# A change to a kernel

A Trainium2 kernel in raw Bass. Each change is traced through the code before it is run; then its result is given, and at the end why.

## The inputs

From the reference program:

~~~python
D_MODEL = 1024
BATCH = 1
SEQ = 512
DEPTH = 1
HEAD_DIM = 128
MIX_WIDTH = D_MODEL
GDN_WIDTH = MIX_WIDTH // 2
RET_WIDTH = MIX_WIDTH - GDN_WIDTH
GDN_HEADS = GDN_WIDTH // HEAD_DIM
RET_HEADS = RET_WIDTH // HEAD_DIM
SHORT_CONV = 4
FFN_CONV = 3
D_FF = ((8 * D_MODEL // 3 + 255) // 256) * 256
CHUNK = 64
RET_ROPE_BASE = 10000.0
EPS = 1e-6
IN_SPLITS = (GDN_WIDTH, GDN_WIDTH, GDN_WIDTH, GDN_WIDTH, GDN_HEADS, GDN_HEADS,
             RET_WIDTH, RET_WIDTH, RET_WIDTH, RET_WIDTH)
IN_COLS = 4 * GDN_WIDTH + 2 * GDN_HEADS + 4 * RET_WIDTH
DEPTH_2 = 2
HEAD_DIM_2 = 64
Q_HEADS = 8
KV_HEADS = 2
GROUP = Q_HEADS // KV_HEADS
ATTN_WIDTH = Q_HEADS * HEAD_DIM_2
KV_WIDTH = KV_HEADS * HEAD_DIM_2
WINDOW = 128
BLOCK = 128
POOL_WIDTH = D_MODEL - ATTN_WIDTH
POOL_WINDOWS = (2, 4, 8, 16)
POOL_GROUPS = len(POOL_WINDOWS)
POOL_GC = POOL_WIDTH // POOL_GROUPS
EVEN_IN = ATTN_WIDTH + 2 * KV_WIDTH + ATTN_WIDTH + POOL_WIDTH + POOL_WIDTH
CONV_WIDTH = D_MODEL
CONV_K = 31
def setup_inputs(seed=0):
    out = dict(first_inputs(seed))
    for name, value in second_inputs(seed + 1).items():
        if name != "x":
            out[name + "_2"] = value
    return out
def setup_inputs(seed=0):
    import zlib
    import numpy as np
    out = dict(_drawn_inputs(seed))
    spreads = {}
    factors = {'gdn_norm_w': 4.504, 'mlp_norm_w': 2.939, 'a_sinks_2': 3.802, 'c_ln_b_2': 4.766}
    for name, (base, spread) in spreads.items():
        noise = np.random.default_rng([zlib.crc32(name.encode()), seed]).standard_normal(out[name].shape)
        drawn = base * np.exp(spread * noise) if base else spread * noise
        out[name] = __import__('jax').numpy.asarray(drawn.astype(out[name].dtype))
    for name, factor in factors.items():
        out[name] = (out[name] * factor).astype(out[name].dtype)
    return out
~~~

## The kernel

This version passes the check below. Parts that the changes do not touch are left out, as marked.

~~~python
import math
from contextlib import ExitStack
import numpy as np
import concourse.bass as bass
from concourse import mybir
P = 128
S = 512
D = 1024
KT = D // P
NB = S // P
H = 4
GW = H * P
IN_COLS = 8 * GW + 2 * H
DFF = 2816
FT = DFF // P
EPS = 1e-6
EXP_SET = 0
LN_EXP_SET = 6
SQRT_SET = 3
SILU_SET = 18
EVEN_IN = 2304
QH = 8
HD2 = 64
CK = 31
NEG = -1e30
F32 = mybir.dt.float32
F32R = mybir.dt.float32r
ACT = mybir.ActivationFunctionType
ALU = mybir.AluOpType
AX = mybir.AxisListType
MUL, ADD, SUB = ALU.mult, ALU.add, ALU.subtract
VECS = [("attn_norm_w", 8), ("mlp_norm_w", 8), ("final_norm_w", 8), ("pre0", 8), ("pre1", 8),
# ... lines 33 to 38 left out
NVEC = _n
U1, U2, U3, U4, U5, U6, U7, U8 = 0, 32, 40, 84, 108, 126, 134, 158
UNITS = 166
M1, M2, M3, M4, M5, M6, M7, M8 = 0, 32, 40, 84, 92, 110, 118, 142
PAIRS = UNITS // 2
FILL = {1: 0, 2: 1, 3: 2, 5: 3, 6: 4, 7: 5, 8: 6}
PE_TAPS = [4, 5, 5, 6, 6, 6, 7, 7]
REST_BANK = [4, 5, 7, 6]
RET_GAP = [19, 20, 23, 24]
QUADS = (U1, U2, U5, U6, U7)
SPLIT_AT = [3, 5, 7]
SUM_AT = [U7 + n for n in (13, 15, 18, 21, 22, 23)]
POOL_SQUARES = 5
SHIFTED_BY_DVE = 3
WIDE = (12, U8, U8 + 4)
def unit_half(n):
    for q in QUADS:
        if 0 <= n - 2 * q < 8:
            return q + (n - 2 * q) % 4, (n - 2 * q) // 4
    return n // 2, n % 2
def halves_when_done(u):
    for q in QUADS:
        if 0 <= u - q < 4:
            return 2 * q + 5 + u - q
    for q in WIDE:
        if 0 <= u - q < 4:
            return 2 * q + 8
    return 2 * u + 2
def wide(u):
    return any(0 <= u - q < 4 for q in WIDE)
def split_when_free(p):
    return 4 * p - 2 if 2 * (p - 2) in QUADS else 4 * (p - 1)
def loads_before(p):
    n = 0
    for q in range(p % 2, p + 1, 2):
        n += 3 if U6 <= 2 * q < U7 else 2
    return n
def build(nc, a, const, out, x_t):
    ctx = ExitStack()
    with ctx:
        base = (nc.sbuf_base + 31) // 32 * 32
        def at(name, shape, dt, off):
            return nc.alloc_sbuf_tensor_at(name, shape, dt, offset=base + off)
        def sem(name):
            return ctx.enter_context(nc.semaphore(name))
        RAW = at("raw", [P, 2, KT, 256], F32, 0)
        WH = at("w_hi", [P, 4, 4, P], F32R, 16384)
        WL = at("w_lo", [P, 4, 4, P], F32R, 24576)
        XA = at("x_a", [P, KT, 2, S], F32R, 32768)
        AR = 65536
        G = 204800
        IDENT = at("ident", [P, P], F32, G)
        ONES = at("ones", [P, P], F32, G + 512)
        RSTD = at("rstd", [P, S], F32, G + 1024)
        ACC = at("acc", [P, S], F32, G + 3072)
        VEC = at("vec", [P, NVEC], F32, G + 5120)
        GCW = at("gdn_conv", [P, 4, 12], F32, G + 5120 + 352)
        MCW = at("mlp_conv", [P, 3, 44], F32, G + 5664)
        DCW = at("dw_conv", [P, CK, KT], F32, G + 6208)
        RCOL = at("rstd_col", [P, NB], F32, G + 7200)
        CB = at("const_bias", [P, 4], F32, G + 7232)
        KQ = at("kq", [P, H, 2, S], F32, AR)
        ROWS = at("rows", [P, 6, P], F32, AR)
        V = at("v", [P, H, S], F32, AR + 16384)
        RV = at("ret_v", [P, H, NB, P], F32, AR + 24576)
        XTOK = at("x_tok", [P, NB, D], F32, AR + 32768)
        XT = at("x_t", [P, KT, S], F32, AR + 16384)
        GT = at("gates", [P, 8, S], F32, AR + 32768)
        M = at("m", [P, NB * H, P], F32, AR + 32768)
        T = at("t", [P, NB * H, P], F32, AR + 40960)
        TT = at("tt", [P, NB * H, P], F32, AR + 49152)
        QKT = at("qkt", [P, NB * H, P], F32, AR + 57344)
        R4 = at("r4", [P, H, S], F32, AR + 57344)
        EB = at("eb", [P, NB * H, P], F32, AR + 65536)
        SQ4 = at("sq4", [P, H, S], F32, AR + 65536)
        XZ = at("xz", [P, NB, H, P], F32, AR + 73728)
        LB = at("lb", [P, NB * H, P], F32, AR + 73728)
        RR = at("rr", [P, H, S], F32, AR + 73728)
        VB = at("vb", [P, H, P], F32, AR + 81920)
        KB = at("kb", [P, H, P], F32, AR + 83968)
        KD = at("kd", [P, H, P], F32, AR + 86016)
        NW = at("nw", [P, H, P], F32, AR + 88064)
        UU = at("uu", [P, H, P], F32, AR + 90112)
        QD = at("qd", [P, H, P], F32, AR + 92160)
        ST8 = at("state", [P, H, P], F32, AR + 94208)
        CS = at("cos_sin", [P, 2, S], F32, AR + 96256)
        DR = at("ret_decay", [P, H, S], F32, AR + 100352)
        RQ = at("rq", [P, 2, S], F32, AR + 108544)
        RK = at("rk", [P, 2, S], F32, AR + 112640)
        RS = at("ret_s", [P, 2, S], F32, AR + 116736)
        PAD = at("pad", [P, 2, S + 4], F32, AR + 120832)
        SC = at("scratch", [P, 4, S], F32, AR + 124960)
        MASK = at("masks", [P, 3 * P + 6 * 64], F32, AR + 133152)
        AB = at("ab", [8, S], F32, AR + 136224)
        ABR = at("ab_raw", [P, KT, 8], F32, AR + 138272)
        SM = at("small", [P, 12, 16], F32, G + 7264)
        ABH = at("ab_hi", [P, KT, 8], F32R, AR + 116736)
        ABL = at("ab_lo", [P, KT, 8], F32R, AR + 116736 + 256)
        ABT = SM[:, 0:2, :].rearrange("p a b -> p (a b)").rearrange("p (c e) -> p c e", e=8)
        UPPER = MASK[:, 0:P]
        LOWER = MASK[:, P:2 * P]
        PAIRM = MASK[:, 2 * P:3 * P]
        GG = SM[:, 2, :]
        BETA = SM[:, 3, :]
        GC = SM[:, 4, :]
        EGC = SM[:, 5, :]
        BEN = SM[:, 6, :]
        KDC = SM[:, 7, :]
        SPR = SM[:, 8, :]
        SPM = SM[:, 9, :]
        SPB = SM[:, 10, :]
        ALD = SM[:, 11, 0:8]
        RES = at("res", [P, KT, S], F32, AR)
        XB = at("x_b", [P, KT, 2, S], F32R, AR + 16384)
        ACTS = at("mlp_act", [P, FT, 2, S], F32R, AR + 49152)
        XT2 = at("x_t2", [P, KT, S], F32, AR + 96256)
        SQ2 = at("sq2", [P, 2, S], F32, AR + 69632)
        PADF = at("pad_f", [P, 4, S + 4], F32, 32768)
        CF = at("conv_f", [P, 4, S], F32, 32768 + 8256)
        PRODF = at("prod_f", [P, 2, S], F32, 32768 + 16448)
        SQ4B = at("sq4b", [P, 2, S], F32, 32768 + 20544)
        A3 = AR + 49152
        QS = at("q_s", [P, 4, S], F32, A3)
        KS = at("k_s", [P, S], F32, A3 + 8192)
        VS = at("v_s", [P, NB, P], F32, A3 + 10240)
        GA = at("ga", [P, 4, S], F32, A3 + 12288)
        GB = at("gb", [P, 4, S], F32, A3 + 20480)
        PL = at("pooled", [P, 4, S], F32, A3 + 28672)
        ALI = at("alibi", [P, QH, 256], F32, A3 + 36864)
        SB = at("scores", [P, 2, 4, 256], F32, A3 + 45056)
        PTS = at("probs_t", [P, 4, 2, P], F32, A3 + 53248)
        MIXF = at("mix_f", [P, 8, S], F32, A3 + 57344)
        PW = at("pool_w", [P, 4, P], F32, A3 + 73728)
        UPD = at("u_pad", [P, 3, S + 16], F32, A3 + 75776)
        ITAB = at("inv_cnt", [P, 4, 16], F32, A3 + 82112)
        AS = at("att_small", [P, 8, 8], F32, A3 + 82368)
        SINK = at("sink", [P, QH], F32, A3 + 82624)
        SQ3 = at("sq3", [P, 2, S], F32, A3 + 82656)
        Y = at("y", [P, KT, S], F32, A3 + 57344)
        YT = at("y_t", [P, 2, S], F32, A3 + 75776)
        GPW = S + CK - 1
        GLU = at("glu", [P, KT, GPW], F32, A3)
        CV = at("conv", [P, KT, S], F32, A3 + 17344)
        GT3 = at("gate3", [P, KT, S], F32, A3 + 57344)
        DG = at("tap_diag", [P, sum(PE_TAPS), P], F32, AR + 16384)
        ABUF = at("a_buf", [P, 4, S], F32, A3 + 41920)
        CT = at("c_t", [P, 2, S], F32, A3 + 50112)
        REST = at("x_by_token", [P, NB, D], F32, A3)
        YTOK = at("y_by_token", [P, NB, D], F32, A3 + 57344)
        WPOST = at("post_w", [P, D], F32, A3 + 75776)
        PS = ctx.enter_context(nc.psum_tensor("ps", [P, 8, S], F32))
        MX = PS[:, 4:8, :]
        MEAN = ABUF[:, 0, :]
        OFF = ABUF[:, 3, :]
# ... lines 193 to 253 left out
        def f32(ap):
            return ap.bitcast(F32)
        def vec(name, k=0):
            c = VEC_AT[name] + k
            return VEC[:, c:c + 1]
        @block.sync
        def _(sp):
            def rows(w, r0, n, c0):
                return w[r0:r0 + n * P, bass.ds(c0, 256)].rearrange("(k p) c -> p k c", p=P)
            def free_slot(p):
                sp.wait_ge(w_lo, split_when_free(p))
            def wide_pair(p, w, r0, c0):
                for k in (0, 2):
                    sp.dma_start(RAW[:, p % 2, 2 * k:2 * k + 4, :].rearrange("p (k t) c -> p k (t c)", t=2),
                                 w[r0 + k * P:r0 + (k + 2) * P, c0:c0 + 512]
                                 .rearrange("(k p) c -> p k c", p=P)).then_inc(raw_in[p % 2], 16)
            def pair(p, slot, w, c0, r0=0, n=8):
                m = n // 2
                for k0, kn in ((0, m), (m, n - m)):
                    sp.dma_start(RAW[:, slot, k0:k0 + kn, :], rows(w, r0 + k0 * P, kn, c0)) \
                        .then_inc(raw_in[slot], 16)
# ... lines 275 to 310 left out
            R = 4 * GW + 8
# ... lines 312 to 399 left out
        def half_k(n):
            u = unit_half(n)[0]
            return 3 if U4 <= u < U5 and ((u - U4) // 2) % 3 == 2 else 4
        def by_heads(n):
            u = unit_half(n)[0]
            return U5 <= u < U5 + 4 or U5 + 6 <= u < U5 + 10
        def raw_half(n):
            kn = half_k(n)
            u, hf = unit_half(n)
            if wide(u):
                return RAW[:, (u // 2) % 2, 2 * (n % 4):2 * (n % 4) + 2, :].rearrange("p k (t c) -> p (k t) c", t=2)
            r = RAW[:, (u // 2) % 2, kn * hf:kn * hf + kn, :]
            t = u % 2
            if by_heads(n):
                return r.rearrange("p k (v t d) -> p k v t d", v=2, t=2)[:, :, :, t, :]
            return r[:, :, t * P:(t + 1) * P]
        def ring_half(w, n):
            w = w[:, n % 4, 0:half_k(n), :]
            return w.rearrange("p k (v d) -> p k v d", v=2) if by_heads(n) else w
        @block.gpsimd
        def _(gp):
            def split_lo(n, later=0):
                gp.wait_ge(w_hi, later + n + 1)
                nc.gpsimd.tensor_tensor(ring_half(WL, n), raw_half(n), f32(ring_half(WH, n)), SUB) \
                    .then_inc(w_lo, 1)
            def unit(u):
                split_lo(2 * u)
                split_lo(2 * u + 1)
            def zero(level, c):
                x = XZ[:, c, :, :].rearrange("p h (b two s) -> p h b two s", two=2, s=2 << level)
                nc.gpsimd.memset(x[:, :, :, 0, :], 0.0).then_inc(xz_ready, 1)
            nc.gpsimd.memset(ONES[:, :], 1.0).then_inc(ones_ready, 1)
            nc.gpsimd.memset(CB[:, 0:1], EPS).then_inc(ones_ready, 1)
            nc.gpsimd.memset(CB[:, 1:2], math.log(P ** -0.5)).then_inc(ones_ready, 1)
            nc.gpsimd.memset(CB[:, 2:3], 1.0).then_inc(ones_ready, 1)
            nc.gpsimd.memset(PAD[:, :, 0:3], 0.0).then_inc(ones_ready, 1)
            def add_squares(st, k0, k1, squares):
                if k0 == 0 and st > 0:
                    gp.wait_ge(rstd_ready, st)
                for k in range(k0, k1):
                    gp.wait_ge(sq_ready, 8 * st + k + 1)
                    if k == 0:
                        nc.gpsimd.tensor_copy(ACC[:, :], squares[:, 0, :]).then_inc(acc_done, 1)
                    else:
                        gp.wait_ge(acc_done, 8 * st + k)
                        nc.gpsimd.tensor_tensor(ACC[:, :], ACC[:, :], squares[:, k % 2, :], ADD) \
                            .then_inc(acc_done, 1)
# ... lines 447 to 478 left out
            def scale(n):
                if n == 0:
                    gp.wait_ge(rstd_ready, 6)
                gp.wait_ge(bank_free, M7 + n + 1)
                t = ABUF[:, n % 4, :] if n < 16 else GT3[:, n - 16, :]
                nc.gpsimd.tensor_tensor(t, t, RSTD[:, :], MUL).then_inc(scaled, 1)
# ... lines 485 to 534 left out
            def table(n):
                nc.scalar.add_instruction(mybir.InstLoadActFuncSet(
                    name=nc.get_next_instruction_name(), act_func_set_id=n,
                    engine=mybir.EngineType.Activation, ins=[], outs=[]))
            def step(ins):
                steps[0] += 1
                ins.then_inc(achain, 1)
                act.wait_ge(achain, steps[0])
            def split_hi(n, i=None):
                p = unit_half(n)[0] // 2
                if n >= UNITS * 2:
                    return
                if i is None:
                    act.wait_ge(raw_in[p % 2], 16 * loads_before(p))
                    if n >= 4:
                        act.wait_ge(half_done, n - 3)
                else:
                    act.wait_ge(raw_in[p % 2], i * 32 + 16 * loads_before(p))
                    act.wait_ge(half_done, i * 8 + n - 3)
                nc.scalar.activation(ring_half(WH, n), raw_half(n), ACT.Copy).then_inc(w_hi, 1)
            def splits(u):
                if u not in QUADS and u - 1 not in QUADS:
                    split_hi(2 * u + 3)
                if u not in QUADS and u + 1 not in QUADS:
                    split_hi(2 * u + 4)
            def operand_hi(src, dst, scale):
                nc.scalar.activation(dst, src, ACT.Copy, scale=scale).then_inc(op_hi, 1)
            def square(st, k, src, dst):
                if k >= 2:
                    act.wait_ge(acc_done, 8 * st + k - 1)
                nc.scalar.activation(dst, src, ACT.Square).then_inc(sq_ready, 1)
            def stat(st):
                table(LN_EXP_SET)
                act.wait_ge(stat_filled, st + 1)
                step(nc.scalar.activation(RSTD[:, :], PS[:, 7, :], ACT.Ln, bias=CB[:, 0:1], scale=1.0 / D))
                nc.scalar.activation(RSTD[:, :], RSTD[:, :], ACT.Exp, scale=-0.5).then_inc(rstd_ready, 1)
# ... lines 571 to 581 left out
            def tile_silu(u):
                act.wait_ge(conv_ready, u + 1)
                d = KQ[:, u % 4, u // 4, :] if u < 8 else V[:, u - 8, :]
                nc.scalar.activation(d, d, ACT.Silu).then_inc(silu_done, 1)
            def values(c):
                act.wait_ge(tok_filled, 2 * c + 2)
                for h in range(H):
                    nc.scalar.activation(VB[:, h, :], PS[:, 5, h * P:(h + 1) * P], ACT.Copy,
                                         scale=BETA[:, 4 * c + h:4 * c + h + 1]).then_inc(tokv_ready, 1)
            def new_values(c):
                act.wait_ge(u_filled, c + 1)
                nc.scalar.activation(UU[:, :, :], PS[:, 7, :].rearrange("p (h v) -> p h v", h=H), ACT.Copy) \
                    .then_inc(u_ready, 1)
            def outputs(c):
                act.wait_ge(so_filled, 2 * c + 1)
                nc.scalar.activation(KQ[:, :, 1, c * P:(c + 1) * P],
                                     PS[:, 6, :].rearrange("p (h i) -> p h i", h=H), ACT.Copy) \
                    .then_inc(o_ready, 1)
            def weights_t(c):
                act.wait_ge(nw_filled, c)
                nc.scalar.activation(NW[:, :, :], PS[:, 6, :].rearrange("p (h c) -> p h c", h=H), ACT.Copy) \
                    .then_inc(nw_ready, 1)
            def ret_out(h):
                act.wait_ge(ro_filled, h + 1)
                nc.scalar.activation(RV[:, h, :, :].rearrange("p b i -> p (b i)"), PS[:, 6, :], ACT.Copy) \
                    .then_inc(ro_ready, 1)
            def ret_norm(r):
                table(LN_EXP_SET)
                act.wait_ge(rssq_filled, r + 1)
                rr = RR[:, 2 * r:2 * r + 2, :]
                step(nc.scalar.activation(rr, MX[:, 0:2, :], ACT.Ln, bias=CB[:, 0:1], scale=1.0 / P))
                nc.scalar.activation(rr, rr, ACT.Exp, scale=-0.5).then_inc(rr_ready, 1)
            def ret_operand(h):
                act.wait_ge(op_src, 8 + h + 1)
                operand_hi(RV[:, h, :, :].rearrange("p b i -> p (b i)"), XA[:, h, 0, :], 1.0)
# ... lines 617 to 712 left out
            def from_residual(k):
                act.wait_ge(bank_free, M2 + k + 1)
                operand_hi(RES[:, k, :], XB[:, k, 0, :], vec("mlp_norm_w", k))
                square(1, k, RES[:, k, :], SQ2[:, k % 2, :])
# ... lines 717 to 751 left out
            def probs(j):
                act.wait_ge(sc_ready, j + 1)
                lo = P if j < 2 else 0
                for t in range(4):
                    nc.scalar.activation(SB[:, j % 2, t, lo:256], SB[:, j % 2, t, lo:256], ACT.Exp,
                                         bias=AS[:, 1, t:t + 1], accum_out=AS[:, 2, t:t + 1]) \
                        .then_inc(p_exp, 1)
                nc.scalar.activation(AS[:, 3, 0:4], AS[:, 3, 0:4], ACT.Exp).then_inc(p_exp, 1)
# ... lines 760 to 823 left out
            def activate(n):
                if n < 16 and n % 2 == 0:
                    return
                act.wait_ge(scaled, n + 1)
                if n < 16:
                    t = ABUF[:, n % 4, :]
                    nc.scalar.activation(t, t, ACT.Sigmoid).then_inc(sig_done, 1)
                else:
                    nc.scalar.activation(GT3[:, n - 16, :], GT3[:, n - 16, :], ACT.Silu).then_inc(gate_done, 1)
# ... lines 833 to 873 left out
            def x_by_token(k):
                act.wait_ge(rest_filled, k + 1)
                nc.scalar.activation(REST[:, :, k * P:(k + 1) * P],
                                     PS[:, REST_BANK[k % 4], :].rearrange("p (b f) -> p b f", b=NB),
                                     ACT.Copy).then_inc(rest_taken, 1)
            def square_by_token(g, b):
                if b < NB - 1:
                    act.wait_ge(y_done, 3 * g + b + 1)
                else:
                    act.wait_ge(half_done, 2 * U8 + 8 * (g + 1))
                if 4 * g + b >= 2:
                    act.wait_ge(ysq_done, 4 * g + b - 1)
                nc.scalar.activation(CT[:, b % 2, :], PS[:, (M8 + b) % 4, :], ACT.Square,
                                     accum_out=AS[:, 0, 4 * g + b:4 * g + b + 1]).then_inc(ysq_done, 1)
            def deviation(b):
                act.wait_ge(yss_ready, b + 1)
                nc.scalar.activation(AS[:, 2, b:b + 1], AS[:, 1, b:b + 1], ACT.Sqrt, bias=CB[:, 0:1],
                                     scale=1.0 / D).then_inc(ysd_ready, 1)
            def scale_first_half(b):
                act.wait_ge(yinv_ready, b + 1)
                nc.scalar.activation(YTOK[:, b, 0:512], YTOK[:, b, 0:512], ACT.Copy,
                                     scale=AS[:, 3, b:b + 1]).then_inc(yhalf_scaled, 1)
# ... lines 896 to 913 left out
        def _(dve):
# ... lines 915 to 917 left out
            def step(ins):
                steps[0] += 1
                ins.then_inc(dchain, 1)
                dve.wait_ge(dchain, steps[0] if late[0] is None else late[0] + steps[0])
            def tile_done(u):
                dve.wait_ge(half_done, halves_when_done(u))
            def operand_lo(f, src, dst_lo, dst_hi, scale=1.0):
                dve.wait_ge(op_hi, f + 1)
                v.scalar_tensor_tensor(out=dst_lo, in0=src, scalar=scale, in1=f32(dst_hi), op0=MUL, op1=SUB) \
                    .then_inc(op_lo, 1)
            def accumulate(st, k, sq):
                n = 8 * st + k
                dve.wait_ge(sq_ready, n + 1)
                if k == 0:
                    v.tensor_copy(ACC[:, :], sq).then_inc(acc_done, 1)
                else:
                    dve.wait_ge(acc_done, n)
                    v.tensor_tensor(ACC[:, :], ACC[:, :], sq, ADD).then_inc(acc_done, 1)
            MX16 = MX.rearrange("p b (h i) -> p (b h) i", h=H)
            def lastdim(ap):
                return ap.unsqueeze(2).broadcast_to([P, 16, P])
            def x_tile(k):
                dve.wait_ge(xt_filled, k + 1)
                v.tensor_copy(XT[:, k, :], PS[:, 4 + k % 4, :]).then_inc(op_src, 1)
# ... lines 942 to 951 left out
            for k in range(KT):
                if k < 4:
                    x_tile(k + 4)
                dve.wait_ge(op_src, k + 1)
                operand_lo(k, XT[:, k, :], XA[:, k, 1, :], XA[:, k, 0, :], vec("attn_norm_w", k))
                if k >= POOL_SQUARES:
                    accumulate(0, k, SC[:, 2 + k % 2, :])
            def conv_tile(u):
                t = {0: 4, 1: 0, 2: 8}[u // 4] + u % 4
                d = KQ[:, u % 4, u // 4, :] if u < 8 else V[:, u - 8, :]
                x = PAD[:, u % 2, :]
                v.tensor_tensor(x[:, 3:3 + S], PS[:, u % 4, :], RSTD[:, :], MUL).then_inc(bank_free, 1)
                dve.wait_ge(bank_free, u + 1)
                step(v.tensor_scalar(d, x[:, 3:3 + S], GCW[:, 3, t:t + 1], None, MUL))
                for i in (2, 1):
                    step(v.scalar_tensor_tensor(out=d, in0=x[:, i:i + S], scalar=GCW[:, i, t:t + 1],
                                                in1=d, op0=MUL, op1=ADD))
                v.scalar_tensor_tensor(out=d, in0=x[:, 0:S], scalar=GCW[:, 0, t:t + 1], in1=d,
                                       op0=MUL, op1=ADD).then_inc(conv_ready, 1)
            SWAP = [i ^ 1 for i in range(32)]
            def rotate_tile(u):
                h = u % 2 + 2 * ((u - 16) // 4)
                d = (RQ if (u - 16) % 4 < 2 else RK)[:, h % 2, :]
                if h >= 2:
                    dve.wait_ge(rs_filled, 4 * (h - 1))
                step(v.tensor_tensor(d, PS[:, u % 4, :], CS[:, 0, :], MUL))
                v.stream_shuffle(SC[:, u % 2, :], PS[:, u % 4, :], SWAP).then_inc(bank_free, 1)
                dve.wait_ge(bank_free, u + 1)
                step(v.tensor_tensor(SC[:, u % 2, :], SC[:, u % 2, :], CS[:, 1, :], MUL))
                v.tensor_tensor(d, d, SC[:, u % 2, :], ADD).then_inc(rot_ready, 1)
            def level(l):
                s = 2 << l
                def half(ap, two):
                    return ap.rearrange("p h (b two s) -> p h b two s", two=2, s=s)[:, :, :, two, :]
                def part(bank, off):
                    return PS[:, bank, off:off + 256].rearrange("p (h b s) -> p h b s", h=H, s=s)
# ... lines 988 to 1000 left out
            def ret_scores(h):
                for jb in range(NB):
                    n = S - jb * P
                    dve.wait_ge(rs_filled, 4 * h + jb + 1)
                    v.tensor_tensor(RS[:, jb % 2, 0:n], PS[:, 4 + jb % 2, 0:n], DR[:, h, 0:n], MUL) \
                        .then_inc(rs_ready, 1)
            def keys(c):
                kt = PS[:, 4, :].rearrange("p (h d) -> p h d", h=H)
                dve.wait_ge(tok_filled, 2 * c + 1)
                if c > 0:
                    step(v.tensor_tensor(KB[:, :, :], kt, BEN[:, 4 * c:4 * c + 4].unsqueeze(2)
                                         .broadcast_to([P, H, P]), MUL))
                    state(c - 1)
                v.tensor_tensor(KD[:, :, :], kt, KDC[:, 4 * c:4 * c + 4].unsqueeze(2)
                                .broadcast_to([P, H, P]), MUL).then_inc(tokk_ready, 1)
                if c > 0:
                    v.tensor_tensor(QD[:, :, :], KQ[:, :, 1, c * P:(c + 1) * P],
                                    EB[:, 4 * c:4 * c + 4, :], MUL).then_inc(qd_ready, 1)
            def state(c):
                dve.wait_ge(so_filled, 2 * c + 2)
                for h in range(H):
                    ps = PS[:, 7, h * P:(h + 1) * P]
                    if c == 0:
                        ins = v.tensor_copy(ST8[:, h, :], ps)
                    else:
                        ins = v.scalar_tensor_tensor(out=ST8[:, h, :], in0=ST8[:, h, :],
                                                     scalar=EB[:, 4 * c + h, P - 1:P], in1=ps,
                                                     op0=MUL, op1=ADD)
                ins.then_inc(s_ready, 1)
            for u in range(U1, U2):
                if u == 8:
                    dve.wait_ge(x_kept, 16)
                if u == 3:
                    tile_done(u)
                    dve.wait_ge(ab_filled, 1)
                    v.tensor_tensor(AB[:, :], PS[0:8, 7, :], RSTD[0:8, :], MUL).then_inc(ab_rows, 1)
                if u == 4:
                    dve.wait_ge(abt_filled, 1)
                    step(v.tensor_copy(ABT, PS[:, 7, 0:32].rearrange("p (c e) -> p c e", e=8)))
                    v.tensor_copy(RCOL[:, :], PS[:, 6, 0:NB]).then_inc(rcol_ready, 1)
                    spm, spr, spb = (x.rearrange("p (c h) -> p c h", h=H) for x in (SPM, SPR, SPB))
                    step(v.tensor_tensor(spr, ABT[:, :, 0:4],
                                         ALD[:, 4:8].unsqueeze(1).broadcast_to([P, NB, H]), ADD))
                    step(v.scalar_tensor_tensor(out=SPM, in0=SPR, scalar=-1.0, in1=SPR, op0=MUL, op1=ALU.min))
                    step(v.tensor_scalar(SPR, SPR, 0.0, None, ALU.max))
                    v.tensor_copy(spb, ABT[:, :, 4:8]).then_inc(sp_in, 1)
                if u == 12:
                    dve.wait_ge(sp_done, 1)
                    gg = GG.rearrange("p (c h) -> p c h", h=H)
                    spr = SPR.rearrange("p (c h) -> p c h", h=H)
                    step(v.tensor_tensor(SPR, SPR, SPM, ADD))
                    step(v.scalar_tensor_tensor(out=gg, in0=spr, scalar=-1.0,
                                                in1=ALD[:, 0:4].unsqueeze(1).broadcast_to([P, NB, H]),
                                                op0=MUL, op1=MUL))
                    step(v.tensor_scalar(SPB, SPB, 1.0, None, ADD))
                    v.reciprocal(BETA, SPB).then_inc(gb_ready, 1)
                    v.tensor_tensor(T[:, :, :], UPPER.unsqueeze(1).broadcast_to([P, 16, P]), lastdim(GG), MUL) \
                        .then_inc(gu_ready, 1)
                    dve.wait_ge(r4_ready, 1)
                    v.tensor_tensor(KQ[:, :, 0, :], KQ[:, :, 0, :], R4[:, :, :], MUL).then_inc(kq_normed, 1)
                if u == 13:
                    dve.wait_ge(gc_filled, 1)
                    v.tensor_copy(GC, PS[:, 4, 0:16]).then_inc(gc_ready, 1)
# ... lines 1064 to 1073 left out
                if u == 16:
# ... lines 1075 to 1081 left out
                    v.scalar_tensor_tensor(out=T[:, :, :], in0=T[:, :, :], scalar=-1.0,
                                           in1=IDENT[:, :].unsqueeze(1).broadcast_to([P, 16, P]),
                                           op0=MUL, op1=ADD).then_inc(t2_ready, 1)
                if 18 <= u <= 23:
                    level(u - 18)
# ... lines 1087 to 1127 left out
            for h in range(H):
                operand_lo(8 + h, RV[:, h, :, :].rearrange("p b i -> p (b i)"), XA[:, h, 1, :], XA[:, h, 0, :])
            dve.wait_ge(rr_ready, 3)
            for h in range(H + 1):
# ... lines 1132 to 1138 left out
                if h >= 1:
                    operand_lo(12 + h - 1, KQ[:, h - 1, 1, :], XA[:, 3 + h, 1, :], XA[:, 3 + h, 0, :])
            def after_residual(k):
                operand_lo(16 + k, RES[:, k, :], XB[:, k, 1, :], XB[:, k, 0, :], vec("mlp_norm_w", k))
                accumulate(1, k, SQ2[:, k % 2, :])
            for k in range(KT):
                tile_done(U2 + k)
                dve.wait_ge(x2_in, 16)
                v.tensor_tensor(RES[:, k, :], PS[:, (M2 + k) % 4, :], XT2[:, k, :], ADD) \
                    .then_inc(bank_free, 1)
                if k >= 1:
# ... lines 1150 to 1156 left out
            PER = 10
            with dve.Fori(0, 11) as i:
                late[0] = i * PER
                for j in range(4):
# ... lines 1161 to 1168 left out
                    step(v.scalar_tensor_tensor(out=d, in0=x[:, 2:2 + S], scalar=w[1], in1=d,
                                                op0=MUL, op1=ADD))
                    ins = v.scalar_tensor_tensor(out=d, in0=x[:, 1:1 + S], scalar=w[0], in1=d,
                                                 op0=MUL, op1=ADD)
                    if j < 2:
                        ins.then_inc(ff_conv, 1)
# ... lines 1175 to 1186 left out
            for k in range(KT):
                tile_done(U4 + 6 * (k // 2) + 4 + k % 2)
                v.tensor_tensor(RES[:, k, :], PS[:, (M4 + k) % 4, :], RES[:, k, :], ADD).then_inc(bank_free, 1)
                if k >= 1:
                    accumulate(2, k - 1, SQ4B[:, (k - 1) % 2, :])
            accumulate(2, KT - 1, SQ4B[:, (KT - 1) % 2, :])
            dve.wait_ge(rstd_ready, 3)
            for k in range(KT + 1):
# ... lines 1195 to 1197 left out
                if k >= 1:
                    dve.wait_ge(op_src, 16 + k)
                    operand_lo(24 + k - 1, RES[:, k - 1, :], XA[:, k - 1, 1, :], XA[:, k - 1, 0, :],
                               vec("pre0", k - 1))
                    if k - 1 >= POOL_SQUARES:
                        accumulate(3, k - 1, SQ3[:, (k - 1) % 2, :])
            step(v.memset(UPD[:, :, 0:16], 0.0))
            def scores(j):
# ... lines 1206 to 1209 left out
                step(v.scalar_tensor_tensor(out=sb, in0=PS[:, 4:6, :].rearrange("p a (t k) -> p (a t) k", t=2)
                                            [:, :, lo:256], scalar=HD2 ** -0.5,
                                            in1=ALI[:, 4 * kv:4 * kv + 4, lo:256], op0=MUL, op1=ADD))
                step(v.tensor_reduce(AS[:, 0, 0:4], sb, AX.X, ALU.max))
                sink = SINK[:, 4 * kv:4 * kv + 4]
# ... lines 1215 to 1217 left out
                dve.wait_ge(p_exp, 5 * (j + 1))
                step(v.tensor_tensor(AS[:, 4, 0:4], AS[:, 2, 0:4], AS[:, 3, 0:4], ADD))
                step(v.reciprocal(AS[:, 4, 0:4], AS[:, 4, 0:4]))
                v.tensor_tensor(sb, sb, AS[:, 4, 0:4].unsqueeze(2).broadcast_to([P, 4, 256 - lo]), MUL) \
                    .then_inc(p_ready, 1)
            def pool(g):
                src = UPD[:, 0, :]
                for i in range(g + 1):
                    dst = UPD[:, 1 + i % 2, :]
                    sh = 1 << i
                    step(v.tensor_tensor(dst[:, 16:], src[:, 16:], src[:, 16 - sh:16 + S - sh], ADD))
                    src = dst
                step(v.scalar_tensor_tensor(out=PL[:, g, :], in0=src[:, 16:], scalar=0.5 ** (g + 1),
                                            in1=UPD[:, 0, 16:], op0=MUL, op1=SUB))
                step(v.tensor_tensor(src[:, 16:32], src[:, 16:32], ITAB[:, g, :], MUL))
                v.tensor_tensor(PL[:, g, 0:16], src[:, 16:32], UPD[:, 0, 16:32], SUB).then_inc(pool_ready, 1)
# ... lines 1234 to 1294 left out
            def taps(n, tiles):
                for _ in range(n):
# ... lines 1297 to 1305 left out
                    if i == own + 1:
                        v.tensor_tensor(CV[:, k, :], CV[:, k, :], CT[:, k % 2, :], ADD).then_inc(cv_ready, 1)
                        continue
                    if i == own:
# ... lines 1310 to 1360 left out
            def weighted(g, b):
                dve.wait_ge(ysq_done, 4 * g + b + 1)
                v.tensor_tensor(YTOK[:, b, g * 512:(g + 1) * 512], PS[:, (M8 + b) % 4, :],
                                WPOST[:, g * 512:(g + 1) * 512], MUL).then_inc(bank_free, 1)
# ... lines 1365 to 1367 left out
            for b in range(NB + 1):
# ... lines 1369 to 1372 left out
                if b >= 1:
# ... lines 1374 to 1379 left out
                    v.scalar_tensor_tensor(out=y, in0=y, scalar=AS[:, 3, c:c + 1], in1=REST[:, c, 512:D],
                                           op0=MUL, op1=ADD).then_inc(ot_ready, 1)
            y = YTOK[:, NB - 1, 0:512]
            v.scalar_tensor_tensor(out=y, in0=y, scalar=AS[:, 3, NB - 1:NB], in1=REST[:, NB - 1, 0:512],
                                   op0=MUL, op1=ADD).then_inc(ot_ready, 1)
        @block.tensor
        def _(pe):
            mm, tr = nc.tensor.matmul, nc.tensor.transpose
            def operand(f):
                pe.wait_ge(op_hi, f + 1)
                pe.wait_ge(op_lo, f + 1)
            def three(out, w_hi_, w_lo_, x_hi_, x_lo_, first, last):
                mm(out, w_hi_, x_hi_, start=first, stop=False)
                mm(out, w_hi_, x_lo_, start=False, stop=False)
                return mm(out, w_lo_, x_hi_, start=False, stop=last)
            def half_unit(n, out, X, k0, kn, first, last, fill=None, later=None):
                for s_ in (w_hi, w_lo):
                    pe.wait_ge(s_, n + 1 if later is None else later + (n + 1))
                for k in range(kn):
                    if fill is not None:
                        operand(8 * fill + k0 + k)
                    ins = three(out, WH[:, n % 4, k, :], WL[:, n % 4, k, :],
                                X[:, k0 + k, 0, :], X[:, k0 + k, 1, :],
                                first and k == 0, last and k == kn - 1)
                ins.then_inc(half_done, 1)
            def deltanet_ssq():
                pe.wait_ge(rsq_ready, 2)
                pe.wait_ge(tokk_ready, 4)
                pe.wait_ge(tokv_ready, 16)
                pe.wait_ge(o_ready, 4)
                for h in range(H):
                    ins = mm(PS[:, 4 + h, :], ONES[:, :], RR[:, h, :], start=True, stop=True)
                ins.then_inc(rssq_filled, 1)
            def unit(u, m, X, fill=None, later=None, mlater=None, midway=None):
                for q in QUADS:
                    if 0 <= u - q < 4:
                        if u == q:
                            for j in range(4):
                                if m >= 4:
                                    pe.wait_ge(bank_free, m + j - 3)
                                half_unit(2 * q + j, PS[:, (m + j) % 4, :], X, 0, 4, True, False,
                                          fill if j == 0 else None)
                                if j == 1 and u == U2:
                                    deltanet_ssq()
                            if midway is not None:
                                stat(midway)
                        half_unit(2 * q + 4 + u - q, PS[:, m % 4, :], X, 4, 4, False, True,
                                  fill if u == q else None)
                        return
                if m >= 4:
                    pe.wait_ge(bank_free, m - 3 if mlater is None else mlater + (m - 3))
                out = PS[:, m % 4, :]
                half_unit(2 * u, out, X, 0, 4, True, False, fill, later)
                half_unit(2 * u + 1, out, X, 4, 4, False, True, fill, later)
            def wide_half(n, X, fill=None, last_of=None):
                q0 = max(q for q in WIDE if q <= n // 2)
# ... lines 1436 to 1450 left out
            def stat(st):
                pe.wait_ge(acc_done, 8 * (st + 1))
                mm(PS[:, 7, :], ONES[:, :], ACC[:, :], start=True, stop=True).then_inc(stat_filled, 1)
            def rstd_columns(n):
                pe.wait_ge(rstd_ready, n)
                for b in range(NB):
                    ins = mm(PS[:, 6, b:b + 1], RSTD[0:1, b * P:(b + 1) * P], ONES[0:1, 0:1],
                             start=True, stop=True)
                return ins
            def x_tile(k):
                if k >= 4:
                    pe.wait_ge(op_src, k - 3)
                for b in range(NB):
                    ins = tr(PS[:, 4 + k % 4, b * P:(b + 1) * P], XTOK[:, b, k * P:(k + 1) * P], IDENT[:, :])
                ins.then_inc(xt_filled, 1)
# ... lines 1466 to 1481 left out
            def ret_head(h):
# ... lines 1483 to 1488 left out
                def score(jb):
                    if 4 * h + jb >= 2:
                        pe.wait_ge(rs_ready, 4 * h + jb - 1)
                    mm(PS[:, 4 + jb % 2, 0:S - jb * P], RK[:, h % 2, jb * P:(jb + 1) * P],
                       RQ[:, h % 2, jb * P:], start=True, stop=True).then_inc(rs_filled, 1)
                def value(jb):
                    pe.wait_ge(rs_ready, 4 * h + jb + 1)
                    ins = mm(PS[:, 6, jb * P:], RV[:, h, jb, :], RS[:, jb % 2, 0:S - jb * P],
                             start=(jb == 0), stop=(jb == NB - 1))
                    if jb == NB - 1:
                        ins.then_inc(ro_filled, 1)
# ... lines 1500 to 1504 left out
            def level(l):
                s = 2 << l
                def half(ap, two):
                    return ap.rearrange("p (b two s) -> p b two s", two=2, s=s)[:, :, two, :]
                for c in range(NB):
# ... lines 1510 to 1514 left out
                    for h in range(H):
                        a_ = 4 * c + h
                        ins = mm(PS[:, 4 + c, h * 64:(h + 1) * 64], M[:, a_, :], half(TT[:, a_, :], 1),
                                 start=True, stop=True)
                    ins.then_inc(xp_filled, 1)
                for c in range(NB):
                    pe.wait_ge(xs_ready, 4 * l + c + 1)
                    pe.wait_ge(xz_ready, 4 * l + c + 1)
                    for h in range(H):
                        a_ = 4 * c + h
                        ins = mm(PS[:, 4 + c, 256 + h * 64:256 + (h + 1) * 64], T[:, a_, :],
                                 half(XZ[:, c, h, :], 1), start=True, stop=True)
                        if l < 5:
                            ins = mm(PS[:, 4 + c, h * 64:(h + 1) * 64], XZ[:, c, h, :],
                                     half(T[:, a_, :], 0), start=True, stop=True)
                    ins.then_inc(txp_filled, 1)
            def by_token(c):
                if c >= 1:
                    pe.wait_ge(tokk_ready, c)
                    pe.wait_ge(tokv_ready, 4 * c)
                for j, bank in ((0, 4), (1, 5)):
                    for h in range(H):
                        src = KQ[:, h, 0, c * P:(c + 1) * P] if j == 0 else V[:, h, c * P:(c + 1) * P]
                        ins = tr(PS[:, bank, h * P:(h + 1) * P], src, IDENT[:, :])
                    ins.then_inc(tok_filled, 1)
            def weights_t(c):
                pe.wait_ge(tokk_ready, c + 1)
                pe.wait_ge(o_ready, c)
                for h in range(H):
                    ins = mm(PS[:, 6, h * P:(h + 1) * P], KB[:, h, :], TT[:, 4 * c + h, :], start=True, stop=True)
                ins.then_inc(nw_filled, 1)
            def new_values(c):
                pe.wait_ge(tokv_ready, 4 * (c + 1))
                if c >= 1:
                    pe.wait_ge(nw_ready, c)
                    pe.wait_ge(s_ready, c)
                for h in range(H):
                    o = PS[:, 7, h * P:(h + 1) * P]
                    ins = mm(o, TT[:, 4 * c + h, :], VB[:, h, :], start=True, stop=(c == 0))
                    if c >= 1:
                        ins = mm(o, NW[:, h, :], ST8[:, h, :], start=False, stop=True)
                ins.then_inc(u_filled, 1)
            def out_and_state(c):
# ... lines 1558 to 1563 left out
                for h in range(H):
                    o = PS[:, 6, h * P:(h + 1) * P]
                    ins = mm(o, UU[:, h, :], QKT[:, 4 * c + h, :], start=True, stop=(c == 0))
                    if c >= 1:
                        ins = mm(o, ST8[:, h, :], QD[:, h, :], start=False, stop=True)
                ins.then_inc(so_filled, 1)
                if c < NB - 1:
                    if c == 0:
                        pe.wait_ge(tokk_ready, 1)
                    for h in range(H):
                        ins = mm(PS[:, 7, h * P:(h + 1) * P], KD[:, h, :], UU[:, h, :], start=True, stop=True)
                    ins.then_inc(so_filled, 1)
            def ret_ssq(r):
                pe.wait_ge(rsq_ready, 1)
                pe.wait_ge(tokk_ready, r + 1)
                pe.wait_ge(tokv_ready, 4 * (r + 1))
                for h in range(2):
                    ins = mm(PS[:, 4 + h, :], ONES[:, :], RR[:, 2 * r + h, :], start=True, stop=True)
                ins.then_inc(rssq_filled, 1)
            for u in range(U1, U2):
                if 12 <= u < 16:
                    wide_half(2 * u, XA)
                    wide_half(2 * u + 1, XA)
                else:
                    unit(u, u, XA, fill=0 if u == 0 else None, midway=0)
                if u == 3:
                    pe.wait_ge(ab_split, 2)
                    pe.wait_ge(rstd_ready, 1)
                    for k in range(KT):
                        ins = three(PS[0:8, 7, :], ABH[:, k, :], ABL[:, k, :], XA[:, k, 0, :], XA[:, k, 1, :],
                                    k == 0, k == KT - 1)
                    ins.then_inc(ab_filled, 1)
                if u == 4:
                    pe.wait_ge(ab_rows, 1)
                    rstd_columns(1)
                    for c in range(NB):
                        ins = tr(PS[:, 7, 8 * c:8 * c + 8], AB[:, c * P:(c + 1) * P], IDENT[0:8, 0:8])
                    ins.then_inc(abt_filled, 1)
                if u == 12 or u == 13:
                    pe.wait_ge(sqk, u - 11)
                    pe.wait_ge(sp_in, 1)
                    pe.wait_ge(rcol_ready, 1)
                    if u == 13:
                        pe.wait_ge(r4_ready, 1)
                        pe.wait_ge(gu_ready, 1)
                        mm(PS[:, 4, 0:16], UPPER, GG, start=True, stop=True).then_inc(gc_filled, 1)
                    for h in (1, 2, 3, 0):
                        if h == 0 and u == 13:
                            pe.wait_ge(gc_ready, 1)
                        ins = mm(PS[:, 4 + h, :], ONES[:, :], SQ4[:, h, :], start=True, stop=True)
                    ins.then_inc(ssq_filled, 1)
                if u == 14:
                    pe.wait_ge(r4_ready, 2)
                    for c in range(NB):
                        ins = mm(PS[:, 4 + c, :], ONES[:, :],
                                 T[:, 4 * c:4 * c + 4, :].rearrange("p h i -> p (h i)"), start=True, stop=True)
                    ins.then_inc(gcb_filled, 1)
                if u == 15 or u == 16:
# ... lines 1622 to 1626 left out
                    for c in range(NB):
                        for h in range(H):
                            ins = mm(PS[:, 4 + c, h * P:(h + 1) * P], KQ[:, h, 0, c * P:(c + 1) * P],
                                     KQ[:, h, u - 15, c * P:(c + 1) * P], start=True, stop=True)
                    ins.then_inc(g_filled if u == 15 else qk_filled, 1)
                if u == 17:
# ... lines 1633 to 1674 left out
            for k in range(KT):
                unit(U2 + k, M2 + k, XA, fill=1 if k == 0 else None)
            pe.wait_ge(rr_ready, 3)
            stat(1)
# ... lines 1679 to 1698 left out
            def probs_t(j):
                pe.wait_ge(p_ready, j + 1)
                if j >= 1:
                    pe.wait_ge(ov_taken, j)
                else:
                    pe.wait_ge(vt_ready, 1)
                for t in range(4):
                    for w in range(1 if j < 2 else 0, 2):
                        ins = tr(PS[:, 6 + t // 2, (2 * (t % 2) + w) * P:(2 * (t % 2) + w + 1) * P],
                                 SB[:, j % 2, t, w * P:(w + 1) * P], IDENT[:, :])
                ins.then_inc(pt_filled, 1)
            def scores(j):
                b, kv = j // 2, j % 2
                r = slice(kv * HD2, (kv + 1) * HD2)
                if j >= 1:
                    pe.wait_ge(sc_ready, j)
                for t in range(4):
                    lo = 0 if b else P
                    ins = mm(PS[:, 4 + t // 2, (t % 2) * 256 + lo:(t % 2 + 1) * 256],
                             QS[r, t, b * P:(b + 1) * P], KS[r, (b - 1) * P + lo:(b + 1) * P],
                             start=True, stop=True)
                ins.then_inc(sc_filled, 1)
            def values(j):
                b, kv = j // 2, j % 2
                r = slice(kv * HD2, (kv + 1) * HD2)
                pe.wait_ge(pt_ready, j + 1)
                for w in range(0 if b else 1, 2):
                    ins = mm(PS[r, 6, :], VS[:, b - 1 + w, r], PTS[:, :, w, :],
                             start=(w == (0 if b else 1)), stop=(w == 1))
                ins.then_inc(ov_filled, 1)
            for u in range(U5, U6):
                n = u - U5
                unit(u, M5 + n, XA, fill=3 if n == 0 else None, midway=3)
                j = n - 6
                if j == 0:
                    pe.wait_ge(bank_free, M5 + 6)
                    pe.wait_ge(rstd_ready, 4)
                    for b in range(NB):
                        ins = tr(PS[:, 7, b * P:(b + 1) * P], SQ3[:, 0, b * P:(b + 1) * P], IDENT[:, :])
                    ins.then_inc(vt_filled, 1)
                if 1 <= j <= 8:
                    probs_t(j - 1)
                if 0 <= j < 8:
                    scores(j)
                if 1 <= j <= 8:
                    values(j - 1)
                if j == 9:
                    pe.wait_ge(ali_in, 64)
                    pe.wait_ge(pool_ready, 4)
                    pe.wait_ge(ov_taken, 8)
                    for g in range(4):
                        ins = mm(PS[:, 4 + g, :], PW[:, g, :], PL[:, g, :], start=True, stop=True)
                    ins.then_inc(py_filled, 1)
            for k in range(KT):
                unit(U6 + k, M6 + k, XB, fill=4 if k == 0 else None)
            pe.wait_ge(py_taken, 4)
            stat(4)
            def conv_part(k):
                pe.wait_ge(glu_ready, k + 1)
                pe.wait_ge(diag_ready, k + 1)
                if k >= 3:
                    pe.wait_ge(cv_ready, k - 2)
                else:
                    pe.wait_ge(py_taken, 4)
                n = PE_TAPS[k]
                for t in range(n):
                    i = CK - n + t
                    ins = mm(PS[:, 4 + k % 3, :], DG[:, sum(PE_TAPS[:k]) + t, :], GLU[:, k, i:i + S],
                             start=(t == 0), stop=(t == n - 1))
                ins.then_inc(cv_filled, 1)
            def channel_sum(last):
                if last:
                    pe.wait_ge(centered_last, 1)
                    pe.wait_ge(mean_ready, 1)
                else:
                    pe.wait_ge(cv_added, KT - 2)
                    pe.wait_ge(rstd_ready, 6)
                mm(PS[:, 7, :], ONES[:, :], CV[:, KT - 1, :] if last else ACC[:, :], start=True, stop=True) \
                    .then_inc(cm_filled, 1)
            conv_after = {2 * k + 4: k for k in range(KT)}
            for n in range(24):
                unit(U7 + n, M7 + n, XA, fill=5 if n == 0 else None, midway=5)
                if n in conv_after:
                    conv_part(conv_after[n])
                if n == 22:
                    channel_sum(False)
            for k in range(KT):
                if k == KT - 2:
                    channel_sum(True)
                if k == 0:
                    pe.wait_ge(cv_ready, 6)
                pe.wait_ge(sq_ready, 48 + k + 1)
                mm(PS[:, 6, :], ONES[:, :], ABUF[:, 1 + k % 2, :], start=(k == 0), stop=(k == KT - 1)) \
                    .then_inc(ln_added, 1)
            def x_by_token(k):
                if k >= 4:
                    pe.wait_ge(rest_taken, k - 3)
                for b in range(NB):
                    ins = tr(PS[:, REST_BANK[k % 4], b * P:(b + 1) * P], RES[:, k, b * P:(b + 1) * P],
                             IDENT[:, :])
                ins.then_inc(rest_filled, 1)
# ... lines 1800 to 1837 left out
_INS = ["x", "attn_norm_w", "w_in", "gdn_conv_w", "gdn_a_log", "gdn_dt_bias", "gdn_norm_w", "w_out",
# ... lines 1839 to 1841 left out
def kernel(**inputs):
# ... lines 1843 to 1846 left out
    for name in _INS:
        x = np.ascontiguousarray(inputs[name])
        arrays["in_" + name] = x
        a[name] = nc.dram_tensor("in_" + name, x.shape, F32, kind="ExternalInput").ap()
    for name, x in constants().items():
        arrays["const_" + name] = x
        const[name] = nc.dram_tensor("const_" + name, x.shape, F32, kind="ExternalInput").ap()
    out = nc.dram_tensor("result", (1, S, D), F32, kind="ExternalOutput").ap()
    x_t = nc.dram_tensor("x_by_feature", (P, KT, S), F32, kind="Internal").ap()
# ... lines 1856 to 1859 left out
~~~

## The check

Each version is built for the chip and then run in the instruction-level simulator with its race detector on. The run must end, and the outputs must be finite and agree with the reference within bounds. A version can fail by a data race, a semaphore race, a deadlock, NaN or inf, wrong values, a read of memory that it has not written, or a refusal by the build. The simulator fills memory that was never written with NaN and refuses most reads of bytes that still belong to an earlier tile.

## Change 1, to the kernel above

~~~diff
--- before.py
+++ after.py
@@ -1033,6 +1033,9 @@
                 if u == 3:
                     tile_done(u)
                     dve.wait_ge(ab_filled, 1)
+                    for r in range(4):
+                        for q in range(4):
+                            v.tensor_tensor(SC[32 * r:32 * r + 32, 0, 0:500], PS[32 * q:32 * q + 32, 4 + r, 3:503], SC[32 * r:32 * r + 32, 0, 0:500], ADD)
                     v.tensor_tensor(AB[:, :], PS[0:8, 7, :], RSTD[0:8, :], MUL).then_inc(ab_rows, 1)
                 if u == 4:
                     dve.wait_ge(abt_filled, 1)
@@ -1589,6 +1592,9 @@
                 if u == 3:
                     pe.wait_ge(ab_split, 2)
                     pe.wait_ge(rstd_ready, 1)
+                    for r in range(4):
+                        q = slice(32 * r, 32 * r + 32)
+                        mm(PS[:, 4 + r, :], XA[q, 0, 0, 0:128], XA[q, 1, 0, :], start=True, stop=True)
                     for k in range(KT):
                         ins = three(PS[0:8, 7, :], ABH[:, k, :], ABL[:, k, :], XA[:, k, 0, :], XA[:, k, 1, :],
                                     k == 0, k == KT - 1)
~~~

### Trace

1. Hunk one (DVE, u == 3, after `dve.wait_ge(ab_filled, 1)`): sixteen `tensor_tensor` adds. For r and q in 0..3, each has in0 `PS[32*q:32*q+32, 4 + r, 3:503]`, with in1 and out both `SC[32*r:32*r+32, 0, 0:500]`. None carries a `then_inc`, and no wait lies between them.
Hunk two (PE, u == 3): four matmuls, lhsT `XA[q, 0, 0, 0:128]`, rhs `XA[q, 1, 0, :]`, each on 32 partitions, out `PS[:, 4 + r, :]` in banks 4, 5, 6, 7. No semaphore is added.

2. Are the matmul operands legal and written? K is 32, M is 128 and N is 512, both operands are F32R, and each output fills one 2 KiB bank. Start partitions 0, 32, 64 and 96 are row-tile positions. `XA[:, 0, 0, :]` and `XA[:, 1, 0, :]` are the high parts for k = 0 and 1, and unit 0 was fed through `operand(8 * fill + k0 + k)`, which waits on `op_hi` and `op_lo`. Both are ready by u = 3.

3. Do the four outputs meet a live bank? Banks 4 to 7 first held the transposes of `x_tile`, copied by DVE with `op_src` increments. PE waited for the operands of all eight k before ending unit 0. Bank 7 then held `stat(0)`, and its reader ends in `rstd_ready`. `pe.wait_ge(rstd_ready, 1)` stands before the new matmuls. Nothing printed still reads those banks.

4. Do different row tiles share a bank? r = 0 goes to bank 4, r = 1 to bank 5, r = 2 to bank 6 and r = 3 to bank 7, so the four are apart. The following `three(PS[0:8, 7, :], ...)` uses all 128 rows and also writes bank 7, after the r = 3 matmul. The Trainium skill's TensorE page states that MATMULs start and complete in program order, and the full-height matmul also includes the last row group. Its k == 0 start clears the written bits of quadrant 0, so AB is computed afresh rather than added to the test product.

5. Are the PSUM reads ordered behind PE? `ins.then_inc(ab_filled, 1)` is on the last `three`, after all four new matmuls, and DVE waits for it. For r = 3, q = 0, rows 0..7 hold the AB sums and rows 8..31 the test product, both finite. Columns 3..502 lie inside 512. PE next touches bank 6 in `rstd_columns(1)` behind `pe.wait_ge(ab_rows, 1)`, which DVE raises on the instruction after the sixteen adds, on a FIFO queue.

6. Are the DVE operands legal? Each add has one PSUM input and one SBUF input, so two PSUM inputs never occur. The start quadrants differ, as at r = 0, q = 1, but the skill's rule concerns two SBUF inputs in different quadrants. Input and output in SC have the same start and exact elementwise overlap. The build has no printed reason to refuse.

7. Are successive adds ordered? First trip: r = 0, q = 0 writes `SC[0:32, 0, 0:500]`; q = 1 reads those same bytes as in1, and so do q = 2 and q = 3. Middle trip: r = 2 does the same on partitions 64..95. Last trip: r = 3, q = 3 reads what q = 2 wrote on 96..127. Each chain has three read-after-write pairs, twelve in all.
No `step(...)` wraps them, so `dchain` is neither incremented nor waited for. The Trainium skill's VectorE page says the pipeline drain does not make a same-engine read-after-write safe, and that a semaphore is needed. `conv_tile` closes the same kind of pair on `d` with `step`. These pairs stay open.

8. Could a held instruction order them? q changes the PSUM start quadrant on each trip, which by the VectorE model may make silicon hold the instruction. That model is a start condition of the engine and no semaphore edge, so the detector has no printed edge to use.

9. Who writes `SC[:, 0, :]` before the first add? The printed early uses are `SC[:, 2 + k % 2, :]` for squares; `rotate_tile` writes slot 0 only from u = 16. Some early ACT, Pool and DVE lines are left out, so an earlier writer cannot be excluded. If there is none, the first add reads NaN fill. The sum reaches no printed consumer, since `rotate_tile` overwrites the slot before it reads it.

10. Weighing: the PE additions are ordered and legal, and the AB values stay correct. The twelve unfenced pairs on SC are present on every schedule and visible in the diff itself. The never-written read of SC is likely but hangs on unseen lines. The forecast is a data race between consecutive VectorE adds on `SC[32 * r:32 * r + 32, 0, 0:500]`, with the unwritten read as the nearest rival.

Verdict before the run: it fails with a data race (chance of passing: 6 in 100).

### Result

The version read memory that it had not written, or went out of bounds.

~~~text
RuntimeError: Attempt to read data for sbuf tensor scratch_93 (id: 50) accessed memory that's uninitialized
~~~

## Trying a fix

Step 9 found this fault: `scratch_93` is `SC`, named `"scratch"`, and the first add at r = 0, q = 0 reads `SC[0:32, 0, 0:500]` unwritten. The repair must fill slot 0 on all partitions, and order that fill and the twelve pairs of step 7.

~~~diff
--- before.py
+++ after.py
@@ -1034,7 +1034,8 @@
                     tile_done(u)
                     dve.wait_ge(ab_filled, 1)
+                    step(v.memset(SC[:, 0, 0:500], 0.0))
                     for r in range(4):
                         for q in range(4):
-                            v.tensor_tensor(SC[32 * r:32 * r + 32, 0, 0:500], PS[32 * q:32 * q + 32, 4 + r, 3:503], SC[32 * r:32 * r + 32, 0, 0:500], ADD)
+                            step(v.tensor_tensor(SC[32 * r:32 * r + 32, 0, 0:500], PS[32 * q:32 * q + 32, 4 + r, 3:503], SC[32 * r:32 * r + 32, 0, 0:500], ADD))
                     v.tensor_tensor(AB[:, :], PS[0:8, 7, :], RSTD[0:8, :], MUL).then_inc(ab_rows, 1)
                 if u == 4:
~~~

The memset writes every byte that the sixteen adds read from `SC`, and each `step` makes DVE wait for its own last write, so both the unwritten read and the twelve open pairs close. `dchain` gains seventeen counts, which `steps[0]` follows before the `Fori` loop. The remaining risks are a left-out line that counts `dchain` absolutely or uses `SC` slot 0, and the read of bank 7 rows 8 to 31. These look small. Chance of passing: 87 in 100.

The patched version passed the check.

The run confirms that the memset and the ordered adds together pass; the patched version was not run on a chip. The patch cures the unwritten read and keeps all sixteen adds and the four matmuls. No run had the memset without the `step` calls, so their need is unproven. The waits after the four q = 3 adds order no pair among the sixteen adds.

## Why change 1 failed

The rule that decides, from the check's statement, is that a VectorE add's read of never-written bytes is refused, even when no output depends on them. Before the change `rotate_tile` shuffles into its slot of `SC` before it reads it. On a chip the adds would take in stale SBUF bytes; no printed line outside the sixteen adds reads the polluted sum, though some lines are left out.

The trace in hindsight. Step 9 left the point as depending on unseen lines, and step 10 ranked it below the race. Two printed facts favoured it: slots 2 and 3 are the ones used for the squares, and the first add reads slot 0 before any pair of adds can conflict. The unwritten read is met at add one, a race at add two at the earliest.

Step 7's count of twelve read-after-write pairs is right, and no `step` separates them in the failing version. Step 8 said a changed PSUM quadrant "may" hold the instruction. By the model on the Trainium skill's VectorE page, every change of q differs from `R[PSUM]`, so all twelve second members are held until earlier Vector work ends. On a chip the model therefore orders them. Whether the detector would report them is still open, because the patched version wraps each add in `step`.

To carry over. When an added VectorE instruction reads an SBUF buffer, even one that it also writes, find the earlier write of exactly those bytes through that buffer before its first execution; if there is none, rank the refusal of that first read ahead of any race between later repetitions.
